# A change to a kernel

A Trainium2 kernel in Tile. Each change is traced through the code before it is run; then its result is given, and at the end why.

## The inputs

From the reference program:

~~~python
D_MODEL = 1024
BATCH = 1
SEQ = 1024
DEPTH = 2
HEAD_DIM = 64
A_HEADS = 4
A_QK_DIM = HEAD_DIM // 2
B_HEADS = 6
B_PATTERNS = ((128, 1), (512, 4), (2048, 16))
C_HEADS = 6
C_KV_HEADS = 2
C_HALF_WINDOW = 128
C_BLOCK = 128
Q_BLOCK = 128
N_ATTN_HEADS = A_HEADS + B_HEADS + C_HEADS
FFN_HIDDEN = -(-(8 * D_MODEL) // (3 * 256)) * 256
LN_EPS = 1e-5
NEG = -1e30
A_Q = A_HEADS * 2 * A_QK_DIM
A_K = A_HEADS * 2 * A_QK_DIM
A_V = A_HEADS * HEAD_DIM
B_Q = B_HEADS * HEAD_DIM
B_K = B_HEADS * HEAD_DIM
B_V = B_HEADS * HEAD_DIM
C_Q = C_HEADS * HEAD_DIM
C_K = C_KV_HEADS * HEAD_DIM
C_V = C_KV_HEADS * HEAD_DIM
IN_SPLITS = (A_Q, A_K, A_V, B_Q, B_K, B_V, C_Q, C_K, C_V)
IN_WIDTH = A_Q + A_K + A_V + B_Q + B_K + B_V + C_Q + C_K + C_V
VALUE_SLOTS = (2, 5, 8)
kernel_name = "hybrid_diff_dilated_swa_deepnorm_encoder"
_drawn_inputs = setup_inputs
def setup_inputs(seed: int = 0) -> dict:
    key = jax.random.key(seed)
    ks = jax.random.split(key, 13)
    beta = (8 * DEPTH) ** -0.25
    f32 = jnp.float32
    x = jax.random.normal(ks[0], (BATCH, SEQ, D_MODEL), f32)
    c = jax.random.normal(ks[1], (BATCH, D_MODEL), f32)
    w_ada = jax.random.normal(ks[2], (DEPTH, D_MODEL, 6 * D_MODEL), f32) * (0.1 * D_MODEL ** -0.5)
    b_ada = 0.02 * jax.random.normal(ks[3], (DEPTH, 6 * D_MODEL), f32)
    col_scale = np.ones((IN_WIDTH,), np.float32)
    off = 0
    for i, w in enumerate(IN_SPLITS):
        if i in VALUE_SLOTS:
            col_scale[off:off + w] = beta
        off += w
    w_in = jax.random.normal(ks[4], (DEPTH, D_MODEL, IN_WIDTH), f32) * (D_MODEL ** -0.5) * jnp.asarray(col_scale)
    lam = 0.1 * jax.random.normal(ks[5], (DEPTH, 4, A_QK_DIM), f32)
    subln_g = 1.0 + 0.02 * jax.random.normal(ks[6], (DEPTH, HEAD_DIM), f32)
    sink = 0.5 * jax.random.normal(ks[7], (DEPTH, C_HEADS), f32)
    w_out = jax.random.normal(ks[8], (DEPTH, D_MODEL, D_MODEL), f32) * (D_MODEL ** -0.5) * beta
    ln_g = 1.0 + 0.02 * jax.random.normal(ks[9], (DEPTH, 2, D_MODEL), f32)
    ln_b = 0.02 * jax.random.normal(ks[10], (DEPTH, 2, D_MODEL), f32)
    w_gu = jax.random.normal(ks[11], (DEPTH, D_MODEL, 2 * FFN_HIDDEN), f32) * (D_MODEL ** -0.5) * beta
    w_down = jax.random.normal(ks[12], (DEPTH, FFN_HIDDEN, D_MODEL), f32) * (FFN_HIDDEN ** -0.5) * beta
    return {"x": x, "c": c, "w_ada": w_ada, "b_ada": b_ada, "w_in": w_in, "lam": lam,
            "subln_g": subln_g, "sink": sink, "w_out": w_out, "ln_g": ln_g, "ln_b": ln_b,
            "w_gu": w_gu, "w_down": w_down}
def setup_inputs(seed=0):
    import zlib
    import numpy as np
    out = dict(_drawn_inputs(seed))
    spreads = {}
    factors = {'b_ada': 2.805, 'subln_g': 8.0, 'sink': 28.276}
    for name, (base, spread) in spreads.items():
        noise = np.random.default_rng([zlib.crc32(name.encode()), seed]).standard_normal(out[name].shape)
        drawn = base * np.exp(spread * noise) if base else spread * noise
        out[name] = __import__('jax').numpy.asarray(drawn.astype(out[name].dtype))
    for name, factor in factors.items():
        out[name] = (out[name] * factor).astype(out[name].dtype)
    return out
~~~

## The kernel

This version passes the check below. Parts that the changes do not touch are left out, as marked.

~~~python
import math
from contextlib import ExitStack
import numpy as np
import concourse.bass as bass
import concourse.tile as tile
from concourse import mybir
F32 = mybir.dt.float32
F32R = mybir.dt.float32r
F16 = mybir.dt.float16
BF16 = mybir.dt.bfloat16
I32 = mybir.dt.int32
AF = mybir.ActivationFunctionType
ALU = mybir.AluOpType
PSUM = bass.MemoryType.PSUM
DRAM = bass.MemoryType.DRAM
T = 1024
D = 1024
P = 128
NCH = 8
FH = 2816
NF = FH // P
DEPTH = 2
EPS = 1e-5
ALPHA = (2 * DEPTH) ** 0.25
BIG = 1e30
SLOPES = [float(np.float32(2.0 ** (-8.0 * i / 16))) for i in range(1, 17)]
SL_C = SLOPES[:6]
SL_A = SLOPES[6:10]
SL_B = SLOPES[10:]
C_ID, C_QS, C_BLK, C_D, C_DC = 0, 128, 136, 138, 138 + 1920
# ... lines 31 to 33 left out
C_ALL = C_I2 + 512
def const_table():
# ... lines 36 to 57 left out
    return t
def span(half):
    return half if isinstance(half, slice) else slice(half * 512, half * 512 + 512)
def parts(a, half):
    return a[half] if isinstance(a, dict) else (a[0][:, span(half)], a[1][:, span(half)])
def run_steps(gen, n=100):
    for _ in range(n):
        if next(gen, gen) is gen:
            return
def paced(gen, marks):
    n = 0
    for m in marks:
        while n < m:
            n += 1
            yield
        next(gen, None)
    for _ in gen:
        yield
class Trunk:
    def __init__(self, ctx, tc, x, c, w_ada, b_ada, w_in, lam, subln_g, sink, w_out, ln_g, ln_b, w_gu, w_down, ct, out):
        self.tc, self.nc = tc, tc.nc
        self.x, self.c, self.w_ada, self.b_ada, self.w_in = x, c, w_ada, b_ada, w_in
        self.lam, self.subln_g, self.sink, self.w_out = lam, subln_g, sink, w_out
        self.ln_g, self.ln_b, self.w_gu, self.w_down, self.ct, self.out = ln_g, ln_b, w_gu, w_down, ct, out
        pool = lambda n, **k: ctx.enter_context(tc.tile_pool(name=n, bufs=1, **k))
# ... lines 83 to 85 left out
        self.ps = pool("ps", space=PSUM)
# ... lines 87 to 89 left out
    BUFS = dict(H=16, O=16, E=3, raw=3, wh=2, wl=2, ST=4, BE=8, tab=1, V1=1, V2=2, bias=2, kc=2, HR=2, HW=16, TA=2, MM=2)
    def t(self, tag, shape=(P, 1024), dt=F32):
        self.n += 1
        if tag in ("S", "AV"):
            return self.psr.tile(list(shape), dt, tag=tag, name=f"{tag}_{self.n}", bufs=self.banks[tag])
        if tag in ("X", "WG", "TG", "MA", "MR", "EX"):
            return self.xr.tile(list(shape), dt, tag=tag, name=f"{tag}_{self.n}", bufs=self.xbufs[tag])
        pool = self.ps if tag in ("TA", "MM") else self.reg if tag in ("H", "BE", "tab", "V1", "V2", "bias", "kc", "HR", "HW") else self.sb
        return pool.tile(list(shape), dt, tag=tag, name=f"{tag}_{self.n}", bufs=self.BUFS[tag])
    def region(self):
        if self.reg is not None:
            self.reg.release()
        self.n += 1
        self.reg = self.tc.alloc_tile_pool(name=f"reg{self.n}", bufs=1, side="right", reuse_waits="tile")
    def xregion(self, **bufs):
        if self.xr is not None:
            self.xr.release()
        self.n += 1
        self.xbufs = bufs
        self.xr = self.tc.alloc_tile_pool(name=f"xr{self.n}", bufs=1, reuse_waits="tile")
    def psum(self, **banks):
        if self.psr is not None:
            self.psr.release()
        self.n += 1
        self.banks = banks
        self.psr = self.tc.alloc_tile_pool(name=f"psr{self.n}", bufs=1, space=PSUM, reuse_waits="tile")
    def small(self, shape, tag, bufs=2, dt=F32):
        self.n += 1
        return self.sb.tile(list(shape), dt, tag=tag, name=f"{tag}_{self.n}", bufs=bufs)
    def const(self, shape, name, dt=F32):
        return self.cp.tile(list(shape), dt, tag=name, name=name)
    def split(self, hi, lo, src):
        self.nc.scalar.copy(hi, src)
        self.nc.vector.tensor_tensor(out=lo, in0=src, in1=hi.bitcast(F32), op=ALU.subtract)
    def setup(self):
        nc = self.nc
        self.ident = self.const([P, P], "ident")
        nc.sync.dma_start(self.ident, self.ct[:, C_ID:C_ID + P])
        crow = self.t("E", (NCH, P))
        nc.sync.dma_start(crow, self.c.rearrange("o (k p) -> (o k) p", p=P))
        ps = self.t("MM", (P, 512))
        nc.tensor.transpose(ps[:, :NCH], crow, self.ident[:NCH, :NCH])
        self.csil = self.const([P, NCH], "csil")
        nc.scalar.activation(self.csil, ps[:, :NCH], AF.Silu)
        self.mean1 = self.const([P, 1], "mean1")
        nc.vector.memset(self.mean1, 1.0 / D)
        self.zero = self.const([1, 64], "zero", BF16)
        nc.vector.memset(self.zero, 0.0)
        self.ones = self.const([P, 1], "ones")
        nc.vector.memset(self.ones, 1.0)
        self.vec, self.der, self.lamneg, self.sinkb, self.subg = [], [], [], [], []
    def setup_vec(self, l):
        nc = self.nc
        rows = self.t("E", (80, P))
        nc.sync.dma_start(rows[0:48], self.b_ada[l].rearrange("(j p) -> j p", p=P))
        nc.sync.dma_start(rows[48:64], self.ln_g[l].rearrange("i (k p) -> (i k) p", p=P))
        nc.sync.dma_start(rows[64:80], self.ln_b[l].rearrange("i (k p) -> (i k) p", p=P))
        ps = self.t("MM", (P, 512))
        nc.tensor.transpose(ps[:, :80], rows, self.ident[:80, :80])
        v = self.const([P, 80], f"vec{l}")
        nc.vector.tensor_copy(v, ps[:, :80])
        self.vec.append(v)
        self.der.append(self.const([P, 48], f"der{l}"))
    def setup_heads(self, l):
        nc = self.nc
        if l == 0:
            self.qs = self.const([P, 8], "qs")
            nc.sync.dma_start(self.qs, self.ct[:, C_QS:C_QS + 8])
            self.blk = self.const([P, 2], "blk")
            nc.sync.dma_start(self.blk, self.ct[:, C_BLK:C_BLK + 2])
        linit = 0.8 - 0.6 * math.exp(-0.3 * l)
        g0 = self.const([P, 1], f"subg{l}")
        col = self.subln_g[l].rearrange("(p o) -> p o", o=1)
        nc.sync.dma_start(g0[:64], col)
        nc.sync.dma_start(g0[64:], col)
        g1 = self.const([P, 1], f"subgs{l}")
        nc.vector.tensor_scalar(out=g1, in0=g0, scalar1=1.0 - linit, scalar2=None, op0=ALU.mult)
        self.subg.append(g1)
        sk = self.const([P, 6], f"sink{l}")
        nc.sync.dma_start(sk, self.sink[l:l + 1, :].to_broadcast([P, 6]))
        self.sinkb.append(sk)
        lm = self.t("E", (P, 128))
        nc.sync.dma_start(lm, self.lam[l:l + 1].rearrange("o a b -> o (a b)").to_broadcast([P, 128]))
        lmv = lm.rearrange("p (a b c) -> p a b c", a=2, b=2)
        pr = self.t("E", (P, 2, 32))
        nc.vector.tensor_tensor(out=pr, in0=lmv[:, :, 0], in1=lmv[:, :, 1], op=ALU.mult)
        dot = self.small([P, 2], "lamd", 1)
        nc.vector.tensor_reduce(out=dot, in_=pr, axis=mybir.AxisListType.X, op=ALU.add)
        ex = self.small([P, 2], "lame", 1)
        nc.scalar.activation(ex, dot, AF.Exp)
        ln = self.const([P, 1], f"lamneg{l}")
        nc.vector.scalar_tensor_tensor(out=ln, in0=ex[:, 1:2], scalar=-linit, in1=ex[:, 0:1], op0=ALU.add, op1=ALU.subtract)
        self.lamneg.append(ln)
    def mod_steps(self, l):
        for l, c in [(l, c) for c in (40, 44)] + [(l + 1, c) for c in range(0, 48, 4)]:
            yield from self.mod_rows(l, c, 4, "MA", "MR")
            yield
            self.mod_finish()
    def mod_block(self, l, c, n, tag, between=None, raws=None):
        for k in self.mod_rows(l, c, n, tag, raws):
            if between is not None:
                between(k)
    def mod_rows(self, l, c, n, tag, raws=None):
        nc = self.nc
        acc = self.t(tag, (P, n * P))
        for k in range(NCH):
# ... lines 196 to 203 left out
            yield k
    def mod_finish(self):
        for a in self.pending:
            self.mod_columns(*a)
        self.pending = []
    def mod_columns(self, l, c, n, acc):
        nc = self.nc
        ps = self.t("MM", (P, 512))
# ... lines 212 to 217 left out
        else:
            nc.vector.scalar_tensor_tensor(out=d, in0=ps[:, :n], scalar=1.0, in1=v, op0=ALU.add, op1=ALU.add)
            if c // 8 in (2, 5):
                nc.vector.tensor_scalar(out=d, in0=d, scalar1=1.0 / ALPHA, scalar2=None, op0=ALU.mult)
    def load_w(self, src, kt, parts=None):
        nc = self.nc
        wh, wl = parts or (self.t("wh", dt=F32R), self.t("wl", dt=F32R))
        for k in range(0, kt, 4):
            n = min(4, kt - k)
            raw = self.t("raw", (P, 512))
            nc.sync.dma_start(raw[:, :n * P].rearrange("p (k m) -> p k m", m=P), src[k * P:(k + n) * P].rearrange("(k p) m -> p k m", p=P))
            with self.tc.high_priority():
                self.split(wh[:, k * P:(k + n) * P], wl[:, k * P:(k + n) * P], raw[:, :n * P])
        return [a[:, :kt * P].rearrange("p (k m) -> p k m", m=P) for a in (wh, wl)]
    def proj(self, ps, w, a, half, order=None):
        for _ in self.proj_steps(ps, w, a, half, order):
            pass
    def proj_steps(self, ps, w, a, half, order=None):
        nc = self.nc
        wh, wl = w
        order = order or range(len(a))
        for k in order:
            ah, al = parts(a[k], half)
            nc.tensor.matmul(ps, wh[:, k], ah, start=k == order[0], stop=False)
            yield
            nc.tensor.matmul(ps, wh[:, k], al, start=False, stop=False)
            yield
            nc.tensor.matmul(ps, wl[:, k], ah, start=False, stop=k == order[-1])
            yield
    def rsqrt(self, v, w):
        nc = self.nc
        y = self.small([P, w], "rsy", 2)
        nc.vector.tensor_scalar(out=y.bitcast(I32), in0=v.bitcast(I32), scalar1=-0.5, scalar2=1597463007.0, op0=ALU.mult, op1=ALU.add)
        for _ in range(3):
            a = self.small([P, w], "rsa", 2)
            nc.vector.tensor_tensor(out=a, in0=y, in1=y, op=ALU.mult)
            nc.vector.scalar_tensor_tensor(out=a, in0=a, scalar=-0.5, in1=v, op0=ALU.mult, op1=ALU.mult)
            z = self.small([P, w], "rsy", 2)
            nc.vector.scalar_tensor_tensor(out=z, in0=a, scalar=1.5, in1=y, op0=ALU.add, op1=ALU.mult)
            y = z
        return y
    def halves(self, tag, w=512):
        while True:
            if tag == "E":
                t = self.t("E")
                yield t[:, :w]
                yield t[:, 512:512 + w]
            else:
                yield self.t(tag, (P, w))
    def modulate(self, X, H, l, b, half, tiles, k):
        d = self.der[l]
        sl = span(half)
        h = next(tiles)
        self.nc.gpsimd.tensor_scalar(out=h, in0=X[k][:, sl], scalar1=d[:, (b + 1) * 8 + k:(b + 1) * 8 + k + 1],
                                     scalar2=d[:, b * 8 + k:b * 8 + k + 1], op0=ALU.mult, op1=ALU.add)
        self.split(*parts(H[k], half), h)
    def add_sum(self, acc, X, d, half):
        sl = span(half)
        if d == 1:
            acc.append(self.t("ST", (P, sl.stop - sl.start)))
            self.nc.gpsimd.tensor_tensor(out=acc[0], in0=X[0][:, sl], in1=X[1][:, sl], op=ALU.add)
        elif d > 1:
            self.nc.gpsimd.tensor_tensor(out=acc[0], in0=acc[0], in1=X[d][:, sl], op=ALU.add)
    def norm(self, X, l, i, half, acc, tag="ST", mod=None, fine=False):
        nc = self.nc
        sl = span(half)
# ... lines 284 to 289 left out
        sums, tiles = [], self.halves(tag, w)
# ... lines 291 to 302 left out
        for b in range(nb):
            for g in range(2):
                nc.tensor.matmul(var[:, b:b + 1], sums[g][:, b * P:(b + 1) * P], self.mean1[:, 0:1], start=g == 0, stop=g == 1)
        v = self.small([P, nb], "var")
        nc.vector.tensor_scalar(out=v, in0=var[:, :nb], scalar1=EPS / ALPHA ** 2, scalar2=None, op0=ALU.add)
# ... lines 308 to 311 left out
        for b in range(nb):
            nc.tensor.matmul(rb[:, b * P:(b + 1) * P], r[:, b:b + 1].to_broadcast([P, P]), self.ident, start=True, stop=True)
        yield
        tiles = self.halves(tag, w)
        if mod is not None:
            H, ml, mb = mod()
            sc, sh = (self.der[ml][:, 8 * j:8 * j + 8] for j in (mb + 1, mb))
            sh1 = self.small([P, 8], "sh1")
            nc.vector.tensor_tensor(out=sh1, in0=bv, in1=sc, op=ALU.mult)
            nc.vector.tensor_tensor(out=sh1, in0=sh1, in1=sh, op=ALU.add)
        for k in range(NCH):
            xs = X[k][:, sl]
            nc.vector.scalar_tensor_tensor(out=xs, in0=xs, scalar=gv[:, k:k + 1], in1=rb, op0=ALU.mult, op1=ALU.mult)
            if mod is not None:
                h = next(tiles)
                nc.gpsimd.tensor_scalar(out=h, in0=xs, scalar1=sc[:, k:k + 1], scalar2=sh1[:, k:k + 1], op0=ALU.mult, op1=ALU.add)
                self.split(*parts(H[k], half), h)
            nc.scalar.activation(xs, xs, AF.Identity, bias=bv[:, k:k + 1])
            if k % 2:
                yield
    def group_a(self, l, H, outs, side, spill):
        nc = self.nc
        w = self.w_in[l]
        L0 = self.small([P, 4, 8], "L0", 1)
        self.n += 1
        keep = self.dr.tile([4, 2, P, T], F32, name=f"ka{self.n}", tag=f"ka{self.n}")
        VT = [[self.t("O", dt=F32R).rearrange("p (b h c) -> p b h c", b=4, h=2) for _ in range(2)] for _ in range(2)]
        for half in range(2):
            sl = slice(half * 512, half * 512 + 512)
            for j in range(2):
                for s, base in ((0, 0), (1, 256)):
                    wt = self.load_w(w[:, base + j * P:base + (j + 1) * P], NCH)
                    ps = self.t(("MM", "TA")[s], (P, 512))
                    self.proj(ps, wt, H, half)
                    hi, lo = self.t("ST", (P, 512), F32R), self.t("ST", (P, 512), F32R)
                    with self.tc.high_priority():
                        if s == 0:
                            q = self.qs[:, j:j + 1]
                            nc.scalar.mul(hi, ps, q)
                            nc.vector.scalar_tensor_tensor(out=lo, in0=ps, scalar=q, in1=hi.bitcast(F32), op0=ALU.mult, op1=ALU.subtract)
                        else:
                            self.split(hi, lo, ps)
                    nc.sync.dma_start(keep[2 * j + s, 0, :, sl], hi.bitcast(F32))
                    nc.sync.dma_start(keep[2 * j + s, 1, :, sl], lo.bitcast(F32))
                    next(side, None)
                wt = self.load_w(w[:, 512 + j * P:512 + (j + 1) * P], NCH)
                ps = self.t("MM", (P, 512))
                self.proj(ps, wt, H, half)
                vt = self.t("ST", (P, 512))
                nc.scalar.copy(vt, ps)
                ps = self.t("TA", (P, 512))
                for b in range(4):
                    nc.tensor.transpose(ps[:, b * P:(b + 1) * P], vt[:, b * P:(b + 1) * P], self.ident)
                v4 = VT[j][half]
                p4 = ps.rearrange("p (b h c) -> p b h c", b=4, h=2)
                nc.scalar.copy(v4[:, :, :, 0:64], p4)
                nc.vector.tensor_tensor(out=v4[:, :, :, 64:128], in0=p4, in1=v4[:, :, :, 0:64].bitcast(F32), op=ALU.subtract)
                next(side, None)
                if j:
                    run_steps(side)
                    if half == 0:
                        side = spill
                        dt = self.t("O", (P, 2048), F16)
                        for a, b in ((0, 1024), (1024, 1920)):
                            st = self.t("E")
                            nc.sync.dma_start(st[:, :b - a], self.ct[:, C_D + a:C_D + b])
                            nc.vector.tensor_copy(dt[:, a:b], st[:, :b - a])
        yield
        stacks, raws, pr, pt = {}, {}, {}, {}
        def stack(j, m):
            Q, K = self.t("X", dt=F32R), self.t("X", dt=F32R)
            for u in range(2):
                nc.sync.dma_start(Q[64 * u:64 * u + 64].bitcast(F32), keep[2 * j, u, 32 * m:32 * m + 32].rearrange("(o p) t -> o p t", o=1).to_broadcast([2, 32, T]))
                nc.sync.dma_start(K[64 * u:64 * u + 64].bitcast(F32), keep[2 * j + 1, :, 32 * m:32 * m + 32])
            stacks[j, m] = (Q, K)
        def probs(a, i):
            j, r = a // 2, a % 2
            if i == 0:
                for m in range(2):
                    stack(j, 2 * r + m)
            e, st = [], self.small([P, 4], "Ast", 4)
            for m in range(2):
                Q, K = stacks[j, 2 * r + m]
                S = self.t("S")
                for half in range(2):
                    sl = span(half)
                    nc.tensor.matmul(S[:, sl], Q[:, i * P:(i + 1) * P], K[:, sl], start=True, stop=True)
                e.append(self.t("EX" if m else "E"))
                nc.vector.tensor_tensor_reduce(out=e[m], in0=S, in1=dt[:, 896 - i * P:1920 - i * P], op0=ALU.add, op1=ALU.min,
                                               scale=SL_A[a], scalar=BIG, accum_out=st[:, m:m + 1])
                l_out = L0[:, a, i:i + 1] if m == 0 else st[:, 2:3]
                nc.scalar.activation(e[m], e[m], AF.Exp, bias=st[:, m:m + 1], scale=-1.0, accum_out=l_out)
                if m == 0:
                    yield
            cf = self.small([P, 2], "Acf", 4)
            nc.vector.reciprocal(cf[:, 0:1], st[:, 2:3])
            nc.vector.scalar_tensor_tensor(out=cf[:, 1:2], in0=L0[:, a, i:i + 1], scalar=self.lamneg[l], in1=cf[:, 0:1], op0=ALU.mult, op1=ALU.mult)
            nc.gpsimd.tensor_scalar(out=e[1][:, 640:], in0=e[1][:, 640:], scalar1=cf[:, 1:2], scalar2=1.0, op0=ALU.mult, op1=ALU.mult)
# ... lines 410 to 468 left out
        self.xregion(X=6, EX=2)
# ... lines 470 to 490 left out
        for _ in range(self.LAST[1]):
            yield
        values(3, 3)
        self.tail = finish(1)
    def project_bc(self, l, H, kqk, kv, n):
        nc = self.nc
        js = (9, 12, 13, 0, 3, 6, 10, 1, 4, 7, 11, 2, 5, 8)
        load = lambda j: self.load_w(self.w_in[l][:, 768 + j * P:768 + (j + 1) * P], NCH)
        wn = load(js[0])
        later, late = None, False
        count = 0
        for x, j in enumerate(js):
            wt = wn
            if x + 1 < len(js):
                wn = load(js[x + 1])
            q = self.qs[:, 2 + j:3 + j] if j < 3 else self.qs[:, j - 4:j - 3] if 9 <= j < 12 else None
            for half in range(2):
                sl = slice(half * 512, half * 512 + 512)
                ps = self.t("MM", (P, 512))
                for _ in self.proj_steps(ps, wt, H, half):
                    count += 1
                    if count == n[0]:
                        count, n = 0, n[1:] + n[:1]
                        if later and late:
                            later()
                            later = None
                        late = later is not None
                        yield
                if 6 <= j < 9 or j == 13:
                    jv = 3 if j == 13 else j - 6
                    vt, vs = self.t("ST", (P, 512)), self.t("ST", (P, 512))
                    nc.scalar.copy(vt, ps)
                    def later(vt=vt, vs=vs, sl=sl, jv=jv):
                        ps = self.t("TA", (P, 512))
                        for b in range(4):
                            nc.tensor.transpose(ps[:, b * P:(b + 1) * P], vt[:, b * P:(b + 1) * P], self.ident)
                        nc.scalar.copy(vs, ps)
                        nc.sync.dma_start(kv[jv, sl].rearrange("(b p) f -> p b f", p=P), vs.rearrange("p (b f) -> p b f", f=P))
                    continue
                jq = j if j < 6 else j - 3
                hi, lo = self.t("ST", (P, 512), F32R), self.t("ST", (P, 512), F32R)
                if q is not None:
                    nc.scalar.mul(hi, ps, q)
                    nc.vector.scalar_tensor_tensor(out=lo, in0=ps, scalar=q, in1=hi.bitcast(F32), op0=ALU.mult, op1=ALU.subtract)
                else:
                    self.split(hi, lo, ps)
                nc.sync.dma_start(kqk[jq, 0, :, sl], hi.bitcast(F32))
                nc.sync.dma_start(kqk[jq, 1, :, sl], lo.bitcast(F32))
        if later:
            later()
    def fetch(self, src, tag="X"):
        t = self.t(tag)
        self.nc.sync.dma_start(t, src)
        return t
    def stack_q(self, src, r, half, tag):
        t = self.t(tag, (P, 2, 512), F32R)
        for o in range(2):
            self.nc.sync.dma_start(t[64 * o:64 * o + 64].bitcast(F32), src[:, 64 * r:64 * r + 64, span(half)].rearrange("u p t -> p u t"))
        return t
    def stack_k(self, src, r, tag):
        t = self.t(tag, dt=F32R)
        self.nc.sync.dma_start(t.bitcast(F32), src[:, 64 * r:64 * r + 64])
        return t
    def scores(self, out, Q, K):
        self.nc.tensor.matmul(out, Q[0], K, start=True, stop=False)
        self.nc.tensor.matmul(out, Q[1], K, start=False, stop=True)
    def groups_bc(self, l, kqk, kv, K, st):
# ... lines 558 to 563 left out
        V, O = {0: self.b_load(kv[0])}, {}
        def pair(j):
            if j not in O:
                O[j] = (self.t("O", dt=F32R), self.t("O", dt=F32R))
            return O[j]
        def scores():
            ks = K
            for j in range(3):
                for half in range(2):
                    if (j, half) != (0, 0):
                        yield from self.b_scores(l, j, half, kqk, ks, st)
                    if j and half == 0:
                        V[j] = self.b_load(kv[j])
                ks = []
        def values():
            for j in range(3):
                for half in range(2):
                    yield from self.b_values(half, V[j], pair(j), *st.pop((j, half)))
# ... lines 582 to 621 left out
    LAG, CLAG = 4, 2
    PACE, LEAD, HEAD = (6,), 2, 2
    LAST, MODS = (1, 1), (8, 16, 24)
    def c_setup(self, l, j):
        nc = self.nc
        sink = self.sinkb[l][:, 2 * j:2 * j + 2]
        nsk = self.small([P, 2], "Cns")
        nc.vector.tensor_scalar(out=nsk, in0=sink, scalar1=-1.0, scalar2=None, op0=ALU.mult)
        return dict(nsk=nsk, sink=sink, mn=self.small([P, 2, 8], "Cmn"), ls=self.small([P, 2, 8], "Cls"), e={}, O=None)
    def c_scores(self, h, c, i, kc):
# ... lines 632 to 636 left out
        S = self.t("S", (P, 512))
# ... lines 638 to 641 left out
        Q = c["Q"][r]
# ... lines 643 to 646 left out
    def c_values(self, l, j, c, u, vc, O):
# ... lines 648 to 677 left out
            def later(i=i, bl=bl, pt=pt):
                cols = slice(i % 4 * P, i % 4 * P + P)
                for x, b in enumerate(bl):
                    for r in range(2):
                        g = (2 * j + r) // 3
                        nc.tensor.matmul(av[64 * r:64 * r + 64, cols], vc[:, i - 1 + b, 64 * g:64 * g + 64], pt[r][:, x * P:(x + 1) * P],
                                         start=x == 0, stop=x == len(bl) - 1)
                if i % 4 == 3:
                    sl = span(i // 4)
                    self.split(O[0][:, sl], O[1][:, sl], av)
# ... lines 688 to 690 left out
        later()
    def b_load(self, kv):
        nc = self.nc
        V1 = self.t("V1", (P, 9, P))
        nc.sync.dma_start(V1[0:64, 0], kv[0:64])
        nc.sync.dma_start(V1[:, 1:8], kv[64:960].rearrange("(b p) f -> p b f", p=P))
        nc.sync.dma_start(V1[0:64, 8], kv[960:1024])
        V2 = self.t("V2", (P, 2, 4, P))
        for jt in range(2):
            nc.sync.dma_start(V2[:, jt], kv[512 * jt:512 * jt + 512].rearrange("(p c) f -> p c f", c=4))
        return V1, V2
    def b_scores(self, l, j, half, kqk, K, st, early=False):
        nc = self.nc
        own = self.small([P, 2, 4, 2, 2], "Bst", 3)
        E = [[None, None], [None, None]]
        Q = []
# ... lines 707 to 722 left out
        for lay in range(2):
            for r in range(2):
# ... lines 725 to 728 left out
                for q2 in range(2):
                    S = self.t("S", (P, 512)).rearrange("p (u k) -> p u k", u=2)
# ... lines 731 to 751 left out
        ex = self.dr.tile([2, 512, 4], F32, name=f"bx{l}{j}{half}", tag=f"bx{l}{j}{half}")
# ... lines 753 to 759 left out
        st[j, half] = (E, own, oth)
        yield
    def b_values(self, half, V, O, E, own, oth):
# ... lines 763 to 766 left out
        M = self.small([P, 16], "BM", 1)
# ... lines 768 to 805 left out
                def later(lay=lay, q=q, i=i, ks=ks, pt=pt):
                    for b in range(2):
                        n = ks[b].stop - ks[b].start
                        for r in range(2):
                            fr = slice(64 * r, 64 * r + 64)
                            v = V2[:n, b, q, fr] if lay else V1[:n, i + b, fr]
                            nc.tensor.matmul(cls[fr, q] if lay else av[fr, q * P:(q + 1) * P], v, pt[:n, (2 * b + r) * P:(2 * b + r + 1) * P],
                                             start=False, stop=lay == 1 and q == 3 and b == 1)
# ... lines 814 to 816 left out
        sl = span(half)
        self.split(O[0][:, sl], O[1][:, sl], av)
        yield
    def residual(self, X, l, b, d, half, ps):
        sl = span(half)
        self.nc.vector.scalar_tensor_tensor(out=X[d][:, sl], in0=ps, scalar=self.der[l][:, b * 8 + d:b * 8 + d + 1], in1=X[d][:, sl], op0=ALU.mult, op1=ALU.add)
    def new_h(self):
        return [(self.t("H", dt=F32R), self.t("H", dt=F32R)) for _ in range(NCH)]
    def new_hg(self):
        H = [{} for _ in range(NCH)]
        for half in range(2):
            for j in range(4):
                hi, lo = self.t("H", dt=F32R), self.t("H", dt=F32R)
                for r in range(2):
                    sl = slice(512 * r, 512 * r + 512)
                    H[4 * r + j][half] = (hi[:, sl], lo[:, sl])
        return H
    def gate(self, l, f, H, half, tag, hidden, side=iter(())):
        nc = self.nc
        sl = span(half)
# ... lines 837 to 851 left out
        for half in range(2):
# ... lines 853 to 868 left out
    def gate_all(self, l, f, H, TS, hidden, last, side):
        nc = self.nc
        q = [slice(256 * i, 256 * i + 256) for i in range(4)]
        raw = []
# ... lines 873 to 877 left out
        ah, al = self.t("wh", dt=F32R), self.t("wl", dt=F32R)
        W = {}
        def ops(name, src):
            hi, lo = self.t("WG", (P, 512), F32R), self.t("WG", (P, 512), F32R)
            self.split(hi, lo, src)
            W[name] = (hi, lo)
# ... lines 884 to 892 left out
        def quarter(name, half, j):
            if name[0] == "T":
                c = q[int(name[1]) - 1]
                return [x[:, c] for x in TS[half, j]]
            k = 4 * (name[1] == "2") + j
            c = slice(256, 512) if name[2] == "1" else slice(0, 256)
            return [x[:, c] for x in H[k][half]]
        def product(tag, w, t):
            ps = self.t(tag, (P, 512))
            wh, wl = W[w]
            for half in range(2):
                o = ps[:, 256 * half:256 * half + 256]
                for j in range(4):
                    c = slice(j * P, j * P + P)
                    th, tl = quarter(t, half, j)
                    nc.tensor.matmul(o, wh[:, c], th, start=j == 0, stop=False)
                    nc.tensor.matmul(o, wh[:, c], tl, start=False, stop=False)
                    nc.tensor.matmul(o, wl[:, c], th, start=False, stop=j == 3)
            return ps
# ... lines 912 to 918 left out
        def step(n):
            p[n] = product(*prods[n])
            next(side, None)
        def after1():
            t["a"] = new("ST")
            nc.scalar.copy(t["a"], p["P1"])
        def after6():
            t["b"] = new("ST")
            tt(t["b"], p["P6"], t["a"], ALU.add)
        def after7():
            t["c"] = new("TG")
            tt(t["c"], p["P7"], t["b"], ALU.add)
        def after5():
            t["d"] = new("TG")
            tt(t["d"], p["P5"], t["c"], ALU.add)
            tt(t["b"], p["P5"], t["b"], ALU.add)
        def after4():
            tt(t["c"], t["c"], p["P4"], ALU.subtract)
        def finish(g, u, side):
            nc.scalar.activation(g, g, AF.Silu)
            nc.gpsimd.tensor_tensor(out=u, in0=u, in1=g, op=ALU.mult)
            nc.sync.dma_start(out[:, :, side], u.rearrange("p (h c) -> p h c", h=2))
# ... lines 941 to 951 left out
        finish(t["b"], t["d"], 0)
    def down_w(self, l, fs, d, parts=None):
        return self.load_w(self.w_down[l][fs[0] * P:(fs[-1] + 1) * P, d * P:(d + 1) * P], len(fs), parts)
    def down(self, l, fs, hid, X, halves, acc=None, w=None, side=iter(()), tags=None, fine=0):
        for d in range(NCH):
            wd = w[d] if w else self.down_w(l, fs, d)
            for half in halves:
                sl = span(half)
                tag = tags[d] if tags else "S" if acc is None else ("MM", "TA")[d % 2]
                S = self.t(tag, (P, sl.stop - sl.start))
# ... lines 962 to 969 left out
    FINE, NORM = 6, (3, 3, 11, 15)
    FIRST = 4
    GROUPS = ((0, 4), (4, 8), (8, 12), (12, 16), (16, 22))
    def ffn(self, l, X, H, side, nxt):
        nc = self.nc
        hidden = [self.dr.tile([P, T], F32, name=f"hid{l}_{f}", tag=f"hid{l}_{f}") for f in range(NF)]
        TS = {}
        sums = self.sums_h(X, l, 3, TS)
        def both():
            for n in range(2 * self.FIRST):
                next(side, None)
                if n % 2:
                    next(sums)
                yield
        for half in range(2):
# ... lines 985 to 988 left out
            if half == 0:
                run_steps(side)
                xs = self.dr.tile([NCH, P, T], F32, name=f"xs{l}", tag=f"xs{l}")
# ... lines 992 to 994 left out
        mods = iter(()) if nxt is None else self.mod_steps(l)
# ... lines 996 to 998 left out
        self.xregion(X=8)
        X = [self.fetch(xs[k], "X") for k in range(NCH)]
        def load(f):
            h = self.t("E")
            nc.sync.dma_start(h, hidden[f])
            hi, lo = self.t("O", dt=F32R), self.t("O", dt=F32R)
            self.split(hi, lo, h)
            return hi, lo
# ... lines 1007 to 1010 left out
            def ahead():
                for f in groups[n + 1]:
                    more.append(load(f))
                    yield
                    yield
# ... lines 1016 to 1038 left out
        def output():
            for i in range(0, NCH, 2):
                yield from self.output(X, i, *rows)
        out = output()
        for q in range(2):
            self.down(l, fs, hid, X, (slice(512 + 256 * q, 768 + 256 * q),), None, w, out)
        run_steps(out)
    def output(self, X, i0, g, b):
        nc = self.nc
        tiles = (i0, i0 + 1)
        o = [self.t("O") for _ in tiles]
        s = [self.small([P, 3], "fin", 4) for _ in tiles]
        for kh in range(2):
            ps = [self.t(tag, (P, 512)) for tag in ("TA", "MM")]
            for k in range(4 * kh, 4 * kh + 4):
                for n, i in enumerate(tiles):
                    nc.tensor.transpose(ps[n][:, k % 4 * P:(k % 4 + 1) * P], X[k][:, i * P:(i + 1) * P], self.ident)
                if k % 4 == 1:
                    yield
            for n in range(2):
                nc.scalar.activation(o[n][:, 512 * kh:512 * kh + 512], ps[n], AF.Identity, accum_out=s[n][:, kh:kh + 1])
            if kh == 0:
                yield
        v = self.small([P, 2], "finv")
# ... lines 1063 to 1068 left out
        r = self.rsqrt(v, 2)
        for n, i in enumerate(tiles):
            nc.vector.scalar_tensor_tensor(out=o[n], in0=o[n], scalar=r[:, n:n + 1], in1=b, op0=ALU.mult, op1=ALU.add)
            nc.sync.dma_start(self.out[0, i * P:(i + 1) * P, :], o[n])
        yield
    def run(self):
        nc, tc = self.nc, self.tc
        self.setup()
        self.xregion(X=8)
        X = [self.t("X") for _ in range(NCH)]
        def load_x(i):
            st = self.t("O")
            nc.sync.dma_start(st, self.x[0, i * P:(i + 1) * P, :])
            for kh in range(2):
                ps = self.t("TA", (P, 512))
                for b in range(4):
                    k = kh * 4 + b
                    nc.tensor.transpose(ps[:, b * P:(b + 1) * P], st[:, k * P:(k + 1) * P], self.ident)
                for b in range(4):
                    k = kh * 4 + b
                    (nc.scalar.copy if b % 2 else nc.vector.tensor_copy)(X[k][:, i * P:(i + 1) * P], ps[:, b * P:(b + 1) * P])
        self.mod_block(0, 8, 8, "O", lambda k: load_x(k // 2) if k % 2 else None)
        self.setup_vec(0)
        self.region()
        self.mod_block(0, 0, 8, "O", None, "BE")
        self.mod_finish()
        self.region()
        H = self.new_h()
        def start(half):
            tiles = self.halves("ST")
            for k in range(NCH):
                self.modulate(X, H, 0, 0, half, tiles, k)
        def rest():
            for i in range(4, NCH):
                load_x(i)
                if i % 2:
                    yield
            start(1)
            self.setup_vec(1)
            yield
        start(0)
        side = rest()
        for l in range(DEPTH):
            xk = self.dr.tile([NCH, P, T], F32, name=f"xk{l}", tag=f"xk{l}")
            O = []
            self.setup_heads(l)
            kqk = self.dr.tile([10, 2, P, T], F32, name=f"kqk{l}", tag=f"kqk{l}")
            kv = self.dr.tile([4, T, P], F32, name=f"kv{l}", tag=f"kv{l}")
            self.psum(S=2)
            def spill(X=X, xk=xk):
                for k in range(NCH):
                    nc.sync.dma_start(xk[k], X[k])
                    if k % 2:
                        yield
            ga, gb = self.group_a(l, H, O, side, spill()), self.project_bc(l, H, kqk, kv, self.PACE)
            next(ga)
            with tc.manual_schedule(engines={mybir.EngineType.PE}):
                for _ in ga:
                    next(gb, None)
                self.xregion(X=8)
                self.psum(S=3, AV=1)
                K, st = [], {}
                head = self.b_scores(l, 0, 0, kqk, K, st, True)
                run_steps(gb, self.LEAD)
                for _ in head:
                    run_steps(gb, self.HEAD)
                    next(self.tail, None)
                run_steps(self.tail)
                run_steps(gb)
            self.region()
            O += self.groups_bc(l, kqk, kv, K, st)
            self.psum(S=4)
            X = [self.fetch(xk[k], "X") for k in range(NCH)]
            self.region()
            H = self.new_hg()
            side = iter(())
            for half in range(2):
                acc = []
                for d in range(NCH):
                    wt = self.load_w(self.w_out[l][:, d * P:(d + 1) * P], NCH)
                    if l == 0 and (half, d) in ((0, 0), (0, 4)):
                        self.mod_finish()
                        self.mod_block(0, 24 + 2 * d, 8, "E")
                    ps = self.t("MM", (P, 512))
                    self.proj(ps, wt, O, half, (0, 1, 5, 6, 7, 2, 3, 4))
                    self.residual(X, l, 2, d, half, ps)
                    self.add_sum(acc, X, d, half)
                    next(side, None)
                self.mod_finish()
                side = self.norm(X, l, 0, half, acc, "ST", lambda: (H, l, 3))
            def nxt():
                if not made:
                    self.region()
                    made.append(self.new_h())
                return made[0]
# ... lines 1164 to 1166 left out
            else:
                X, side = self.ffn(l, X, H, side, nxt)
                H = made[0]
# ... lines 1170 to 1172 left out
def trunk(tc, *args):
    with ExitStack() as ctx:
        Trunk(ctx, tc, *args).run()
_INS = ["x", "c", "w_ada", "b_ada", "w_in", "lam", "subln_g", "sink", "w_out", "ln_g", "ln_b", "w_gu", "w_down"]
def kernel(**inputs):
# ... lines 1178 to 1181 left out
    for name in _INS:
        a = np.ascontiguousarray(inputs[name])
        arrays[f"in_{name}"] = a
        args.append(nc.dram_tensor(f"in_{name}", a.shape, mybir.dt.from_np(a.dtype), kind="ExternalInput").ap())
    ct = const_table()
    arrays["in_ct"] = ct
    args.append(nc.dram_tensor("in_ct", ct.shape, F32, kind="ExternalInput").ap())
    args.append(nc.dram_tensor("out_0", (1, T, D), F32, kind="ExternalOutput").ap())
# ... lines 1190 to 1194 left out
~~~

## The check

Each version is built for the chip and then run in the instruction-level simulator with its race detector on. The run must end, and the outputs must be finite and agree with the reference within bounds. A version can fail by a data race, a semaphore race, a deadlock, NaN or inf, wrong values, a read of memory that it has not written, or a refusal by the build. The simulator fills memory that was never written with NaN and refuses most reads of bytes that still belong to an earlier tile. Tile gives a tile its slot at its first write; tiles of one tag take their slots in the order in which the code first writes them, while other ready work may be reordered; a deadlock over slots is found when the kernel is built. The race detector takes semaphore waits and drains, with what follows from them, as order. Queue order serves between TensorE's matmuls and transposes, except in the row-tile case below; on another engine it does not order a compute instruction's write after an earlier compute instruction's read, whatever the distance. It also counts as data races, when nothing orders them, two engines on one PSUM bank and 32-partition quadrant, reads included; two matmuls from different row tiles of one tiling mode into one bank and quadrant; and two Pool instructions in which different Q7 cores both read or both write the same 16 partitions, the cores being counted from each operand's start partition. A wait on an engine's compute instruction covers its earlier compute instructions. Most reads of SBUF or PSUM bytes last written under another tensor's name are refused, padding included.

## Change 1, to the kernel above

~~~diff
--- before.py
+++ after.py
@@ -138,6 +138,7 @@
         self.ones = self.const([P, 1], "ones")
         nc.vector.memset(self.ones, 1.0)
         self.vec, self.der, self.lamneg, self.sinkb, self.subg = [], [], [], [], []
+        self.setup_vec(0)
     def setup_vec(self, l):
         nc = self.nc
         rows = self.t("E", (80, P))
@@ -329,53 +330,111 @@
             nc.scalar.activation(xs, xs, AF.Identity, bias=bv[:, k:k + 1])
             if k % 2:
                 yield
-    def group_a(self, l, H, outs, side, spill):
+    def first(self, X, H, half, side):
+        nc = self.nc
+        d, v = self.der[0], self.vec[0]
+        def mods(k):
+            acc = self.t("raw", (P, 256))
+            for h in range(2):
+                raw = self.t("O").rearrange("p (r b c) -> p r b c", r=4, b=2)
+                src = self.w_ada[0, 512 * h:512 * h + 512].rearrange("(r p) (b c) -> p r b c", p=P, b=6)
+                for b in range(2):
+                    nc.sync.dma_start(raw[:, :, b], src[:, :, b, k * P:(k + 1) * P])
+                for r in range(4):
+                    c = self.csil[:, 4 * h + r:4 * h + r + 1]
+                    row = raw[:, r].rearrange("p b c -> p (b c)")
+                    if h + r == 0:
+                        nc.vector.tensor_scalar(out=acc, in0=row, scalar1=c, scalar2=None, op0=ALU.mult)
+                    else:
+                        nc.vector.scalar_tensor_tensor(out=acc, in0=row, scalar=c, in1=acc, op0=ALU.mult, op1=ALU.add)
+            ps = self.t("MM", (P, 512))
+            for b in range(2):
+                nc.tensor.matmul(ps[:, b:b + 1], acc[:, b * P:(b + 1) * P], self.ones[:, 0:1], start=True, stop=True)
+            nc.vector.tensor_tensor(out=d[:, k:k + 1], in0=ps[:, 0:1], in1=v[:, k:k + 1], op=ALU.add)
+            nc.vector.scalar_tensor_tensor(out=d[:, 8 + k:9 + k], in0=ps[:, 1:2], scalar=1.0, in1=v[:, 8 + k:9 + k], op0=ALU.add, op1=ALU.add)
+        if half == 0:
+            mods(0)
+        xs = [self.t("O") for _ in range(4)]
+        for i, t in enumerate(xs):
+            nc.sync.dma_start(t, self.x[0, (4 * half + i) * P:(4 * half + i + 1) * P, :])
+        out = [self.t(tag, (P, 512)) for tag in ("S", "S", "S", "S", "MM", "TA")]
+        tiles = self.halves("ST")
+        for k in range(NCH):
+            if half == 0 and k + 1 < NCH:
+                mods(k + 1)
+            raw = self.t("E")[:, :768]
+            nc.sync.dma_start(raw, self.w_in[0, k * P:(k + 1) * P, :768])
+            ps = self.t("TA", (P, 512))
+            for i, t in enumerate(xs):
+                nc.tensor.transpose(ps[:, i * P:(i + 1) * P], t[:, k * P:(k + 1) * P], self.ident)
+            nc.scalar.copy(X[k][:, span(half)], ps)
+            self.modulate(X, H, 0, 0, half, tiles, k)
+            wh, wl = self.t("wh", dt=F32R), self.t("wl", dt=F32R)
+            self.split(wh[:, :768], wl[:, :768], raw)
+            ah, al = parts(H[k], half)
+            for c in range(6):
+                w = slice(c * P, c * P + P)
+                nc.tensor.matmul(out[c], wh[:, w], ah, start=k == 0, stop=False)
+                nc.tensor.matmul(out[c], wh[:, w], al, start=False, stop=False)
+                nc.tensor.matmul(out[c], wl[:, w], ah, start=False, stop=k == NCH - 1)
+            if k % 2:
+                next(side, None)
+        return out
+    def group_a(self, l, H, outs, side, spill, first):
         nc = self.nc
         w = self.w_in[l]
         L0 = self.small([P, 4, 8], "L0", 1)
         self.n += 1
         keep = self.dr.tile([4, 2, P, T], F32, name=f"ka{self.n}", tag=f"ka{self.n}")
         VT = [[self.t("O", dt=F32R).rearrange("p (b h c) -> p b h c", b=4, h=2) for _ in range(2)] for _ in range(2)]
+        def keep_qk(j, s, half, ps):
+            sl = span(half)
+            hi, lo = self.t("ST", (P, 512), F32R), self.t("ST", (P, 512), F32R)
+            with self.tc.high_priority():
+                if s == 0:
+                    q = self.qs[:, j:j + 1]
+                    nc.scalar.mul(hi, ps, q)
+                    nc.vector.scalar_tensor_tensor(out=lo, in0=ps, scalar=q, in1=hi.bitcast(F32), op0=ALU.mult, op1=ALU.subtract)
+                else:
+                    self.split(hi, lo, ps)
+            nc.sync.dma_start(keep[2 * j + s, 0, :, sl], hi.bitcast(F32))
+            nc.sync.dma_start(keep[2 * j + s, 1, :, sl], lo.bitcast(F32))
+        def keep_v(j, half, ps):
+            vt = self.t("ST", (P, 512))
+            nc.scalar.copy(vt, ps)
+            ps = self.t("TA", (P, 512))
+            for b in range(4):
+                nc.tensor.transpose(ps[:, b * P:(b + 1) * P], vt[:, b * P:(b + 1) * P], self.ident)
+            v4 = VT[j][half]
+            p4 = ps.rearrange("p (b h c) -> p b h c", b=4, h=2)
+            nc.scalar.copy(v4[:, :, :, 0:64], p4)
+            nc.vector.tensor_tensor(out=v4[:, :, :, 64:128], in0=p4, in1=v4[:, :, :, 0:64].bitcast(F32), op=ALU.subtract)
         for half in range(2):
-            sl = slice(half * 512, half * 512 + 512)
-            for j in range(2):
-                for s, base in ((0, 0), (1, 256)):
-                    wt = self.load_w(w[:, base + j * P:base + (j + 1) * P], NCH)
-                    ps = self.t(("MM", "TA")[s], (P, 512))
-                    self.proj(ps, wt, H, half)
-                    hi, lo = self.t("ST", (P, 512), F32R), self.t("ST", (P, 512), F32R)
-                    with self.tc.high_priority():
-                        if s == 0:
-                            q = self.qs[:, j:j + 1]
-                            nc.scalar.mul(hi, ps, q)
-                            nc.vector.scalar_tensor_tensor(out=lo, in0=ps, scalar=q, in1=hi.bitcast(F32), op0=ALU.mult, op1=ALU.subtract)
+            if first is not None:
+                ps = first(half, side)
+                for j in range(2):
+                    for s in range(2):
+                        keep_qk(j, s, half, ps[2 * s + j])
+                    keep_v(j, half, ps[4 + j])
+            else:
+                for j in range(2):
+                    for s in range(3):
+                        wt = self.load_w(w[:, 256 * s + j * P:256 * s + (j + 1) * P], NCH)
+                        ps = self.t(("MM", "TA")[s % 2], (P, 512))
+                        self.proj(ps, wt, H, half)
+                        if s < 2:
+                            keep_qk(j, s, half, ps)
                         else:
-                            self.split(hi, lo, ps)
-                    nc.sync.dma_start(keep[2 * j + s, 0, :, sl], hi.bitcast(F32))
-                    nc.sync.dma_start(keep[2 * j + s, 1, :, sl], lo.bitcast(F32))
-                    next(side, None)
-                wt = self.load_w(w[:, 512 + j * P:512 + (j + 1) * P], NCH)
-                ps = self.t("MM", (P, 512))
-                self.proj(ps, wt, H, half)
-                vt = self.t("ST", (P, 512))
-                nc.scalar.copy(vt, ps)
-                ps = self.t("TA", (P, 512))
-                for b in range(4):
-                    nc.tensor.transpose(ps[:, b * P:(b + 1) * P], vt[:, b * P:(b + 1) * P], self.ident)
-                v4 = VT[j][half]
-                p4 = ps.rearrange("p (b h c) -> p b h c", b=4, h=2)
-                nc.scalar.copy(v4[:, :, :, 0:64], p4)
-                nc.vector.tensor_tensor(out=v4[:, :, :, 64:128], in0=p4, in1=v4[:, :, :, 0:64].bitcast(F32), op=ALU.subtract)
-                next(side, None)
-                if j:
-                    run_steps(side)
-                    if half == 0:
-                        side = spill
-                        dt = self.t("O", (P, 2048), F16)
-                        for a, b in ((0, 1024), (1024, 1920)):
-                            st = self.t("E")
-                            nc.sync.dma_start(st[:, :b - a], self.ct[:, C_D + a:C_D + b])
-                            nc.vector.tensor_copy(dt[:, a:b], st[:, :b - a])
+                            keep_v(j, half, ps)
+                        next(side, None)
+            run_steps(side)
+            if half == 0:
+                side = spill
+                dt = self.t("O", (P, 2048), F16)
+                for a, b in ((0, 1024), (1024, 1920)):
+                    st = self.t("E")
+                    nc.sync.dma_start(st[:, :b - a], self.ct[:, C_D + a:C_D + b])
+                    nc.vector.tensor_copy(dt[:, a:b], st[:, :b - a])
         yield
         stacks, raws, pr, pt = {}, {}, {}, {}
         def stack(j, m):
@@ -1076,52 +1135,32 @@
         self.setup()
         self.xregion(X=8)
         X = [self.t("X") for _ in range(NCH)]
-        def load_x(i):
-            st = self.t("O")
-            nc.sync.dma_start(st, self.x[0, i * P:(i + 1) * P, :])
-            for kh in range(2):
-                ps = self.t("TA", (P, 512))
-                for b in range(4):
-                    k = kh * 4 + b
-                    nc.tensor.transpose(ps[:, b * P:(b + 1) * P], st[:, k * P:(k + 1) * P], self.ident)
-                for b in range(4):
-                    k = kh * 4 + b
-                    (nc.scalar.copy if b % 2 else nc.vector.tensor_copy)(X[k][:, i * P:(i + 1) * P], ps[:, b * P:(b + 1) * P])
-        self.mod_block(0, 8, 8, "O", lambda k: load_x(k // 2) if k % 2 else None)
-        self.setup_vec(0)
-        self.region()
-        self.mod_block(0, 0, 8, "O", None, "BE")
-        self.mod_finish()
         self.region()
         H = self.new_h()
-        def start(half):
-            tiles = self.halves("ST")
-            for k in range(NCH):
-                self.modulate(X, H, 0, 0, half, tiles, k)
+        self.psum(S=4)
         def rest():
-            for i in range(4, NCH):
-                load_x(i)
-                if i % 2:
-                    yield
-            start(1)
+            yield
+            self.setup_heads(0)
+            yield
+            yield
             self.setup_vec(1)
-            yield
-        start(0)
         side = rest()
+        first = lambda half, side: self.first(X, H, half, side)
         for l in range(DEPTH):
             xk = self.dr.tile([NCH, P, T], F32, name=f"xk{l}", tag=f"xk{l}")
             O = []
-            self.setup_heads(l)
+            if l:
+                self.setup_heads(l)
             kqk = self.dr.tile([10, 2, P, T], F32, name=f"kqk{l}", tag=f"kqk{l}")
             kv = self.dr.tile([4, T, P], F32, name=f"kv{l}", tag=f"kv{l}")
-            self.psum(S=2)
             def spill(X=X, xk=xk):
                 for k in range(NCH):
                     nc.sync.dma_start(xk[k], X[k])
                     if k % 2:
                         yield
-            ga, gb = self.group_a(l, H, O, side, spill()), self.project_bc(l, H, kqk, kv, self.PACE)
+            ga, gb = self.group_a(l, H, O, side, spill(), None if l else first), self.project_bc(l, H, kqk, kv, self.PACE)
             next(ga)
+            self.psum(S=2)
             with tc.manual_schedule(engines={mybir.EngineType.PE}):
                 for _ in ga:
                     next(gb, None)
~~~

### Trace

1. The diff, hunk by hunk.
 - `setup`: ends with `self.setup_vec(0)` (tags E and MM, constants `vec0`, `der0`).
 - New `first`: `mods` (raw, O, MM), x loads (O), six accumulators (four S, one MM, one TA), transposes (TA), weights (E, wh, wl), X and H writes.
 - `group_a`: gains `first`; `keep_qk` and `keep_v` hold the old bodies. The s loop covers 0 to 2.
 - `run`: `load_x`, both opening `mod_block` calls and `start` are gone; `psum(S=4)` comes before the loop. `rest` holds `setup_heads(0)` and `setup_vec(1)`. `psum(S=2)` moves behind `next(ga)`.

2. Is everything `setup_vec(0)` needs present in `setup`? `self.ident`, `self.vec` and `self.der` are set above the call. E comes from `sb` and MM from `ps`, so neither `xr` nor `reg` is touched. The three DMAs fill rows 0:48, 48:64 and 64:80, all 80 rows that the transpose reads. This closes.

3. Does `mods` index the weights correctly? The 6144 columns split into b=6, c=1024. For k=0, h=0, b=0 the source is [128, 4, 128], and `raw[:, :, b]` of the (4, 2, 128) view has the same shape: 1024 floats in total, all written by the two b trips. Row block r of half h is feature chunk 4h+r, and the scalar is `csil[:, 4*h+r]`. For k=7 the columns are 896:1024. `row` is contiguous, 256 wide, equal to `acc`. The first term (h+r==0) overwrites and the other seven add, so all 1024 rows are covered.

4. Do the two tiny matmuls disturb each other? Both use `start=True` in one bank. The Trainium skill (PSUM page) says `first_mm` clears the bits over the bank, not the data, so column 0 keeps its value when column 1 is written. Each column is complete after one matmul with K=128, M=128. Nothing accumulates afterwards. VectorE then reads one PSUM operand per instruction, which is legal.

5. Are the right `der` columns filled? b=0 gives `d[:, k] = sum + v[:, k]`, the shift; b=1 gives `d[:, 8+k] = sum + 1 + v[:, 8+k]`, the scale. `modulate` with b=0 reads `8+k` as scale and `k` as shift. `mods(0)` precedes the loop and `mods(k+1)` precedes chunk k+1's `modulate`; at k=7 none is called. All eight pairs exist before half 1. Columns 16:24 were not produced by the removed blocks (c=8 and c=0, each n=8), so their producer lies in left-out lines and is untouched. `pending` must already have been initialised outside the removed calls; that line is left out.

6. PSUM space in `first`: S=4 at (P, 512) is four banks, MM two, TA two, eight in all. The former S=2 tiles of 1024 floats also took four. Can the held MM and TA tiles block the rotation? First writes of MM: `mods(0)`, `mods(1)`, `out[4]` at k=0, then `mods(2)` and on. `out[4]` gets the slot freed by `mods(0)`'s two VectorE reads; `mods(2)` gets the slot freed by `mods(1)`. From then one slot is held and one turns over. Slots come from a free pool, so a held tile does not block its neighbour.

7. TA likewise: transposes at k=0 take one slot and `out[5]` the other. Transposes at k=1 wait only for the ScalarE copy into X[0], which waits on nothing later. `setup_vec(1)` at k=7 needs one MM slot, free after `mods(7)`. `keep_v(0)` reads `out[4]` and transposes through the free TA; `keep_v(1)` copies `out[5]` out first. Half 1's S tiles wait for half 0's `keep_qk` reads, which are earlier in the code. No cycle.

8. Do six open accumulation groups clear each other's bits? Each has its own bank; every start is at k==0, every stop at k==7, with three matmuls per chunk. Transposes and `mods` land in the other TA and MM banks. All use the full array, so different row tiles do not arise.

9. X and H. Half 1, i=3 loads x rows 896:1024; four blocks fill all 512 columns of `ps` before the copy into `X[k][:, 512:1024]`. `modulate` reads exactly those columns; `split` writes the H half that the matmuls read. The moving operand is 512 wide. The Pool operation touches only SBUF.

10. Weights: `w_in` rows k*128 on and columns 0:768 fill `raw`, and wh, wl get the same 768. Chunks c=0,1 are q, 2,3 are k, 4,5 are v. `keep_qk(j, s)` takes `ps[2*s+j]`: q 0,1 and k 2,3; `keep_v` takes 4+j. Correct. Both operands are F32R, written as such by `split`.

11. Slots in SBUF: O in half 0 holds xs 4, two VT tiles at the end, and `mods` raws at two per call, out of 16. In half 1: VT up to 4, dt 1, xs 4. raw, E, wh and ST tiles have short lives. X and H take their old sizes, and no tag grows.

12. Is `self.qs` present for `keep_qk`? `rest` is stepped at k=1 (bare yield), k=3 (`setup_heads(0)`), k=5 (bare yield after it), k=7 (`setup_vec(1)`). `keep_qk` comes afterwards. `subg`, `sinkb` and `lamneg` keep layer order, since `if l:` handles layer 1; `vec` and `der` keep it, since `setup_vec(0)` runs in `setup`, before `setup_vec(1)`.

13. Could `spill` store X before half 1 is written? In half 1 it is stepped at k=1, storing X[0] and X[1], both complete; at k=3 X[2], X[3]; at k=7 X[6], X[7]. The copies precede in code, so Tile orders each store.

14. Does the lambda's late binding matter? X and H are rebound only after `next(ga)` has run both halves, so they still name the first tiles.

15. Layer 1: offsets 256*s + j*P give 0, 256, 512 plus 128j, as before; tags MM, TA, MM match; `side` steps are three per j; `run_steps(side)` still follows j=1. Its `side` now runs with the PSUM pool that `ffn` leaves. Norm's PSUM tags and part of `ffn` are left out; group A's projection itself uses only MM and TA.

16. Does moving `psum(S=2)` harm the live accumulators? When `next(ga)` returns, every reader of the S tiles is already traced. The new pool uses `reuse_waits="tile"`, so its tiles wait for those reads. `probs` first asks for S after the move, getting the two-bank shape. Removed locals such as `sl` are redefined inside the printed users; lines 410 to 468 are left out.

17. Weighing: no fault has appeared in bounds, order or slots. The riskiest new access is the pair of accumulators `out[4]`, `out[5]` held in the two-slot MM and TA tags while other tiles pass; it closes because each passing tile is released by `nc.scalar.copy(X[k][:, span(half)], ps)` or by the two `d` updates. The remaining doubt is layer 1's `side` under another PSUM pool. The forecast is a pass.

Verdict before the run: it passes the check (chance of passing: 86 in 100).

### Result

The version passed the check.

## Why change 1 passed

A near version read memory that it had not written, or went out of bounds:

~~~text
RuntimeError: Attempt to read data for sbuf tensor X_7_93 (id: 16) accessed memory that's partially uninitialized
~~~

From that version to this one:

~~~diff
--- before.py
+++ after.py
@@ -378,5 +378,6 @@
                 nc.tensor.matmul(out[c], wh[:, w], al, start=False, stop=False)
                 nc.tensor.matmul(out[c], wl[:, w], ah, start=False, stop=k == NCH - 1)
-            next(side, None)
+            if k % 2:
+                next(side, None)
         return out
     def group_a(self, l, H, outs, side, spill, first):
~~~

The place where this change could most easily break is the X spill. In the kernel before the change, `run_steps(side)` finished `rest()`, and with it every `load_x`, before `side = spill`, so X was complete. Now the second half of X is written inside `first` while `spill` is being stepped.

One `next` on `spill` stores two tiles, because it yields only at `if k % 2:`. In half 1 the guarded step first runs at k=1. By then `nc.scalar.copy(X[k][:, span(half)], ps)` has filled X[0] and X[1]. At k=3 it stores X[2] and X[3], at k=5 X[4] and X[5], and at k=7 X[6] and X[7]. The margin is zero: each step's second tile was filled in the same trip.

The near version lacked the guard. Its first step at k=0 stored X[0] and then X[1], whose columns 512:1024 had no writer yet. Its message names `X_7_93`. If `self.n` starts at 0 (`__init__` is left out), the printed calls make X[0] number 6 and X[1] number 7, so this is likely that tile.

The rule comes from the check and the message: a plain DMA's read of unwritten SBUF is refused. Tile orders a store only after writes traced before it, so a copy issued later in the code cannot protect it.

The trace in hindsight. The forecast was right. Step 13 decided it: it paired the stores at k=1, 3 and 7 with finished X tiles. Step 17's list of releases is incomplete: the MM tile of `setup_vec(1)` is released by `nc.vector.tensor_copy(v, ps[:, :80])`, and the TA tile of `keep_v(0)` by its two reads into `v4`.

Step 17 ranked the held `out[4]` and `out[5]` as riskiest, though the near version's failure lies at the spill pacing of step 13.

Steps 5, 15 and 16 leaned on left-out lines (`pending`, the producer of columns 16:24, the PSUM pool during layer 1's `side`, and lines 410 to 468). The pass settles these for the simulator: no missing value, slot deadlock or refusal came of them. Nothing about the chip was run.

To carry over. When a generator that stores tiles in pairs is interleaved with the loop that fills them, count which tiles each `next` reads against the trip that writes their last columns, starting from the first trip.
